# A change to a kernel

A Trainium2 kernel in raw Bass. Each change is traced through the code before it is run; then its result is given, and at the end why.

## The inputs

From the reference program:

~~~python
D_MODEL = 2048
BATCH = 1
SEQ = 256
DEPTH = 1
GRID_W = 64
CTX_LEN = 256
N_MIXERS = 3
N_MOD = 6
EPS = 1e-6
NEG_INF = -1e30
D_FF = 5632
FFN_CONV = 3
CHUNK = 128
A_WIDTH = 2 * D_MODEL
A_GROUPS = 16
NA_HEADS = 16
NA_HEAD_DIM = D_MODEL // NA_HEADS
NA_KH_MAX = 8
NA_KW = 16
RNN_WIDTH = D_MODEL
RNN_HEADS = 16
RNN_HEAD_DIM = RNN_WIDTH // RNN_HEADS
RNN_CONV = 4
RG_C = 8.0
N_A_LAYERS = (DEPTH + N_MIXERS - 1) // N_MIXERS
N_B_LAYERS = (DEPTH + N_MIXERS - 2) // N_MIXERS
N_C_LAYERS = (DEPTH + N_MIXERS - 3) // N_MIXERS
DEPTH_2 = 2
CHUNK_2 = 64
N_META = 16
ROPE_THETA = 500000.0
NORM_EPS = 1e-5
N_A_LAYERS_2 = DEPTH_2 // 2
N_B_LAYERS_2 = DEPTH_2 - N_A_LAYERS_2
A_HEADS = 8
A_HEAD_DIM = D_MODEL // (2 * A_HEADS)
A_ROT = A_HEAD_DIM // 4
A_QBLOCK = 128
B_HEAD_DIM = 64
B_Q_HEADS = D_MODEL // B_HEAD_DIM
B_KV_HEADS = 4
B_GROUP = B_Q_HEADS // B_KV_HEADS
B_ROT = B_HEAD_DIM // 4
WINDOW = 128
WINDOW_CHUNKS = WINDOW // CHUNK_2
_drawn_inputs = setup_inputs
def setup_inputs(seed=0):
    out = dict(first_inputs(seed))
    for name, value in second_inputs(seed + 1).items():
        if name != "x":
            out[name + "_2"] = value
    return out
def setup_inputs(seed=0):
    import zlib
    import numpy as np
    out = dict(_drawn_inputs(seed))
    spreads = {}
    factors = {'ffn_conv_b': 3.44,
     'a_norm_2': 3.418,
     'a_lambda_q2_2': 3.05,
     'a_subln_2': 6.989,
     'kv_norm_2': 8.0,
     'b_norm_2': 8.0,
     'b_sinks_2': 8.0,
     'final_norm_2': 2.751}
    for name, (base, spread) in spreads.items():
        noise = np.random.default_rng([zlib.crc32(name.encode()), seed]).standard_normal(out[name].shape)
        drawn = base * np.exp(spread * noise) if base else spread * noise
        out[name] = jnp.asarray(drawn.astype(out[name].dtype))
    for name, factor in factors.items():
        out[name] = (out[name] * factor).astype(out[name].dtype)
    return out
~~~

## The kernel

This version passes the check below. Parts that the changes do not touch are left out, as marked.

~~~python
from contextlib import ExitStack
import concourse.bass as bass
from concourse import mybir
F32 = mybir.dt.float32
F32R = mybir.dt.float32r
ALU = mybir.AluOpType
ACT = mybir.ActivationFunctionType
AX = mybir.AxisListType
P = 128
D = 2048
T = 256
NM = 16
L = T + NM
KT = D // P
# ... lines 15 to 22 left out
BLK = ((0, 128), (128, 16), (144, 128))
# ... lines 24 to 34 left out
G_GATE = G_A + 12
G_AOUT = G_GATE + 4
G_KV = G_AOUT + 4
G_B = G_KV + 1
# ... lines 39 to 57 left out
KB = 1024
BASE = 16512
O_RAW, O_HI, O_LO = BASE, BASE + 32 * KB, BASE + 48 * KB
O_XT = BASE + 64 * KB
O_V = BASE + 98 * KB
O_W = BASE + 130 * KB
O_ACC = BASE + 164 * KB
O_H = BASE + 180 * KB
O_ADA = BASE + 196 * KB
O_S = BASE + 204 * KB
def at(G, t):
    return G + t // 8, t % 8
# ... lines 70 to 77 left out
F_PART_AT = {10: (0, 0, 64), 16: (1, 1, 64), 17: (0, 2, 80), 22: (2, 3, 64), 23: (1, 4, 80), 28: (3, 5, 64),
# ... lines 79 to 81 left out
B_SCALE = (52, 53, 54)
Y_TURN_AT = (11, 19, 27, 33)
B_TURN_AT = (13, 21, 29, 35)
B_IN_AT = {}
# ... lines 86 to 91 stand in the diff
    return x[:, c0:c0 + 2 * (P + NM)].rearrange("p (b q) -> p b q", q=P + NM)[:, :, 0:P]
def tiles_at(t, first):
    return range(6) if t == first else range(2 * t - 4, 2 * t - 2) if 4 < t < 10 else ()
class Own:
    def __init__(self, eng, sem, base=0):
        self.eng, self.sem, self.base, self.n = eng, sem, base, 0
# ... lines 98 to 101 left out
def units_before(G):
    return 8 * G - 64
def program(nc, a, out):
    with ExitStack() as ctx:
        sems = {}
        def sem(name):
            if name not in sems:
                sems[name] = ctx.enter_context(nc.semaphore(name))
            return sems[name]
        def place(name, shape, off, dt=F32):
            return nc.alloc_sbuf_tensor_at(name, shape, dt, offset=off)
        raw = place("raw", [P, 4, 2, 2, 512], O_RAW)
        rawv = place("rawv", [P, 4, D], O_RAW)
        whi = place("whi", [P, 4, 2, 512], O_HI, F32R)
        wlo = place("wlo", [P, 4, 2, 512], O_LO, F32R)
        xth = place("xth", [P, KT, T], O_XT, F32R)
        xtl = place("xtl", [P, KT, T], O_XT + 17408, F32R)
        xmh_ = place("xmh_", [P, KT * L + NM], O_XT, F32R)
        xml_ = place("xml_", [P, KT * L + NM], O_XT + 17408, F32R)
        xmh, xml = (x[:, 0:KT * L].rearrange("p (k q) -> p k q", q=L) for x in (xmh_, xml_))
        v = place("v", [P, 8, 2, 512], O_V)
        ush = place("ush", [P, 32, T], O_V, F32R)
        usl = place("usl", [P, 32, T], O_W, F32R)
# ... lines 125 to 143 left out
        dg = place("dg", [P, 3, P], O_V + 21 * KB)
# ... lines 145 to 177 left out
        tabB = place("tabB", [P, 2, L], O_V + 8704)
# ... lines 179 to 185 left out
        rb_b = place("rb_b", [P, 2, P], O_ACC + 12 * KB)
# ... lines 187 to 195 left out
        ident = place("ident", [P, P], O_S)
        ones = place("ones", [P, P], O_S + 512)
        cols = place("cols", [P, 114], O_S + 1024)
# ... lines 199 to 214 left out
        ps = ctx.enter_context(nc.psum_tensor("ps", [P, 8, 512], F32))
        C_C, C_G0, C_G1, C_AN, C_KVN, C_BN = (slice(16 * i, 16 * i + 16) for i in range(6))
        C_BS, C_SUB = 96, 112
        ld = [sem(f"slab{i}_loaded") for i in range(4)]
        ada_used = sem("ada01_used")
        hi_ready, lo_ready, unit_used = sem("hi_ready"), sem("lo_ready"), sem("unit_used")
# ... lines 221 to 231 left out
        def _(sp):
            def slab(G, q, w, k, col):
                if isinstance(G, int) and G == G_IN:
                    sp.wait_ge(ada_used, 4 * (G - 1) + q + 1)
                else:
                    sp.wait_ge(lo_ready, units_before(G) - 8 + 2 * q + 2)
                dst = raw[:, q].rearrange("p u k n -> p (u k) n")
                sp.dma_start(dst, tiles(w)[k][:, :, bass.ds(col, 512)]).then_inc(ld[q], 16)
# ... lines 240 to 243 left out
            for j in range(2):
                for i0, loop in (((0, False), (1, True)) if j == 0 else ((0, True),)):
                    def four(i):
                        for q in range(4):
# ... lines 248 to 250 left out
                            sp.dma_start(rawv[:, q], src).then_inc(ld[q], 16)
# ... lines 252 to 294 left out
        def _(pool):
            pool.memset(ident[:, :], 0.0).then_inc(sem("pool_own"), 1)
            pool.memset(ones[:, :], 1.0).then_inc(sem("const_ready"), 1)
# ... lines 298 to 321 left out
            def rsqrt(name, cin, cout, w, scale, eps, parts=P):
                x, y = st[0:parts, cin:cin + w], st[0:parts, cout:cout + w]
                pool.tensor_scalar(x, x, scale, eps, ALU.mult, ALU.add).then_inc(sem("rs1"), 1)
# ... lines 325 to 342 left out
            pool.wait_ge(sem("dg"), DG_AT["n2"])
# ... lines 344 to 374 left out
        def _(act):
            def load(dst, src, name):
                act.dma_start(dst, src).then_inc(sem(name), 16)
            def cast(G, r, first=False):
                if r % 2 == 0:
                    act.wait_ge(ld[r // 2], G * 16 + 16)
# ... lines 381 to 394 stand in the diff
                    if b:
                        act.wait_ge(sem("ss_" + name), b)
                    act.activation(junk[0:w, :], src, ACT.Square,
                                   accum_out=st[0:w, cin + b:cin + b + 1]).then_inc(sem("ss_" + name), 1)
            def part(name, n, srcs, i, col=64):
                nb = len(srcs)
                for b, src in enumerate(srcs):
# ... lines 402 to 407 left out
                    act.activation(junk_out, src[:, bass.ds(n * 512, 512)].rearrange("p (o n) -> p o n", o=1),
                                   ACT.Square, accum_out=st[0:w, bass.ds(n * nb + (col + b), 1)])\
                       .then_inc(sem("part"), 1)
            def spread(name, t, dests, first=4):
                for k in tiles_at(t, first):
                    act.wait_ge(sem("nt"), TILES0[name] + k + 1)
                    for e, (n, xh, gain, shift) in enumerate(dests):
# ... lines 415 to 418 left out
                        if shift is None:
                            hi = act.activation(dst, src, ACT.Copy, scale=gain[:, k:k + 1])
                        else:
                            if k > 1:
                                act.wait_ge(sem("nl"), TILES0[name] + k - 1)
                            act.activation(ntmp[:, k % 2, 0:n], src, ACT.Identity, bias=shift[:, k:k + 1],
                                           scale=gain[:, k:k + 1])
                            hi = act.activation(dst, src, ACT.Identity, bias=shift[:, k:k + 1], scale=gain[:, k:k + 1])
                        hi.then_inc(sem("nh"), 1)
# ... lines 428 to 439 left out
            def v_out(c, par):
                act.wait_ge(unit_used, c * 8 + 8)
# ... lines 442 to 467 left out
            def u_out(c, par):
                act.wait_ge(unit_used, c * 8 + 72)
# ... lines 470 to 478 left out
            def u_chunk(c, par, first=False, last=False):
                for r in range(8):
# ... lines 481 to 492 left out
                    if r == 6:
                        act.wait_ge(sem("ws_turned"), c + 1)
                        act.wait_ge(sem("rs"), RS_AT["v"])
                        for tok in range(2):
                            act.activation(wsc[:, tok].rearrange("p g q -> p (g q)"), ps[:, 6, 0:256], ACT.Copy,
                                           scale=st[:, 12 + tok:13 + tok]).then_inc(sem("wsc_ready"), 1)
# ... lines 499 to 537 left out
            def taps(y, bank, blk, fsem):
                for n in range(4):
                    act.activation(y[:, n], ps[:, bank + n, 0:T], ACT.Identity, bias=cw[:, 3, bass.ds(blk + n, 1)],
                                   scale=cw[:, 1, bass.ds(blk + n, 1)]).then_inc(sem(fsem), 1)
            def value_out(F):
                act.wait_ge(unit_used, units_of(F) + 16)
                taps(yv, 4, F * 4 + 44, "yv_ready")
            def h_out(F, f):
                act.wait_ge(sem("hs_done"), F + 1)
                act.activation(hth[:, bass.ds(f * 4, 4), :], hs[:, :, :], ACT.Copy).then_inc(sem("hth_ready"), 1)
            def a_in(t):
                if t in F_PART_AT:
                    n, i, col = F_PART_AT[t]
# ... lines 551 to 555 left out
                if t - 4 in A_TURN_AT:
                    k = A_TURN_AT.index(t - 4)
                    act.wait_ge(sem("nt"), TILES0["a"] + k + 1)
                    act.activation(token_cols(xmh_, k * L), token_cols(ps[:, 4 + k % 3, :], 0), ACT.Copy, scale=again[:, k:k + 1])\
                       .then_inc(sem("nh"), 1)
                if t == 14:
                    act.wait_ge(sem("meta_gained"), 1)
                    act.activation(xmh[:, :, P:P + NM], mt[:, :, :], ACT.Copy).then_inc(sem("meta_high"), 1)
            for p, ((f0, nf), (gu, gd)) in enumerate(zip(FPARTS, G_FFN)):
                ubase = units_before(gu) - 16 * f0
                units_of = lambda F, ub=ubase: F * 16 + ub
                def pair(f, first=False):
                    F = f + f0
                    for t in range(16):
# ... lines 570 to 573 left out
                        if t == 11:
                            act.wait_ge(unit_used, units_of(F) + 8)
# ... lines 576 to 611 left out
            def banks_out(n, G, func, dst, done):
                for c in range(4):
                    if c < 3:
                        act.wait_ge(bank_done, n * 3 + (c + 1))
                    else:
                        act.wait_ge(unit_used, units_before(G))
# ... lines 618 to 636 left out
            def group_act(j, t, before=True):
                if t == 1:
# ... lines 639 to 641 left out
                    act.activation(qt[:, :, :], qs[:, :, :], ACT.Copy).then_inc(sem("qk_moved"), 1)
                    act.activation(kt_[:, :, :], ks[:, :, :], ACT.Copy).then_inc(sem("qk_moved"), 1)
# ... lines 644 to 652 left out
            def heads(j, items=True, before=True):
                for t in range(24):
# ... lines 655 to 668 left out
                    cast(*at(G_A + j * 3, t))
# ... lines 670 to 674 left out
            def gate_out(g):
                for c in range(4):
                    act.wait_ge(sem("bank_read"), (12 + g) * 4 + (c + 1))
                    act.activation(gth[:, c, :], g2[:, c, :], ACT.Tanh, scale=0.5).then_inc(sem("gth_ready"), 1)
            def oth_out(g):
                act.wait_ge(sem("g_prod"), g + 1)
                act.activation(oth[:, 4 * g:4 * g + 4, :], g2[:, :, :], ACT.Copy).then_inc(sem("oth_ready"), 1)
            for t in range(40):
# ... lines 683 to 691 left out
                cast(*at(G_GATE, t))
            def y_out(j):
                banks_out(16 + j, G_AOUT + (j + 1), ACT.Copy, yt, "bank_read")
            for t in range(8, 40):
                if t % 8 == 3:
                    y_out(t // 8 - 1)
                if t in B_PART_AT:
                    j = B_PART_AT.index(t)
                    act.wait_ge(sem("y_added"), 3 * j + 3)
# ... lines 701 to 714 stand in the diff
                    act.wait_ge(sem("b_max"), n + 1)
                    act.activation(st[:, 136:140], st[:, 132:136], ACT.Exp).then_inc(sem("b_sexp"), 1)
                    for i in range(4):
                        act.activation(eb_[:, i, 0:nk], sb_[:, i, 0:nk], ACT.Exp, bias=st[:, 128 + i:129 + i],
                                       accum_out=st[:, 140 + i:141 + i]).then_inc(sem("b_exp"), 1)
                for n in quads(t, 6):
                    act.wait_ge(sem("b_wturned"), n + 1)
                    for kb in range(2 + n // 2 % 2):
                        w = BLK[kb][1]
                        cp = act.activation(wtb[0:w, kb], ps[0:w, TURN_BANK[kb], :].rearrange("p (i q) -> p i q", q=P),
                                            ACT.Copy)
                    cp.then_inc(sem("b_wt"), 1)
                for n in quads(t, 7):
# ... lines 728 to 730 left out
                    act.activation(rr[:, :, :], ps[:, 2, 256:512].rearrange("p (k q) -> p k q", q=P),
                                   ACT.Copy).then_inc(sem("rr_ready"), 1)
            def pair_out(n, func, dst, done):
                for tok in range(2):
                    if tok == 0:
                        act.wait_ge(sem("pair_done"), n + 1)
                    else:
                        act.wait_ge(unit_used, units_before(G_B + n + 1))
                    r = B_SCALE[2 * tok]
                    act.activation(dst[:, tok, :], ps[:, tok + (4 if n == 0 else 0), :], func, scale=st[:, r:r + 1])\
                       .then_inc(sem(done), 1)
            def gate_out(j):
                for b in range(2):
# ... lines 744 to 749 stand in the diff
                    act.wait_ge(unit_used, units_before(G_KV + 1))
                    act.activation(kk[:, :, :], ps[:, 0:4, 0:L], ACT.Copy).then_inc(sem("kk_raw"), 1)
                    load(tabq[:, :, :, :], a["tab_q"], "tabq_loaded")
                    load(sinkb[:, :], a["b_sinks_2"].broadcast_to([P, 32]), "tabq_loaded")
# ... lines 754 to 760 stand in the diff
                if t % 8 == 3 and t > 8:
                    n = t // 8 - 1
                    if n < 4:
                        act.wait_ge(sem("kd_ready"), 64)
                        pair_out(n, ACT.Copy, qx, "pair_read")
# ... lines 766 to 768 left out
                if t - 4 in Q_TURN_AT:
                    j = Q_TURN_AT.index(t - 4)
                    act.wait_ge(sem("q_turned"), j + 1)
                    for tok in range(2):
                        cp = act.activation(qtb[:, j, :, tok * P:tok * P + P],
                                            ps[:, 5 + tok, :].rearrange("p (k q) -> p k q", q=P), ACT.Copy)
                    cp.then_inc(sem("qtb_ready"), 1)
                if t % 8 == 6 and t > 40:
                    j = t // 8 - 5
# ... lines 778 to 788 stand in the diff
                    if r == 5:
                        act.wait_ge(sem("resid_b"), j * 2)
                        part("z", j - 1, [h[:, 0], h[:, 1]], j - 1)
                    cast(G_BOUT + j, r)
            act.wait_ge(sem("resid_b"), 8)
            part("z", 3, [h[:, 0], h[:, 1]], 3)
        @block.vector
        def _(dve):
            def lo(G, r):
# ... lines 798 to 810 stand in the diff
                    dve.wait_ge(ada_step, k * 2 + (half - 1))
                y = acc[:, slot, half * 1024:half * 1024 + 1024]
                dve.scalar_tensor_tensor(out=y, in0=ada[:, half], scalar=ccol[:, bass.ds(kt, 1)], in1=y,
                                         op0=ALU.mult, op1=ALU.add).then_inc(ada_step, 1)
            def total(name, outs, col=64, end=None):
                nb = outs.shape[1]
                dve.wait_ge(sem("part"), PART_AT[name] + 4 * nb if end is None else end)
                dve.tensor_reduce(outs, st[:, col:col + 4 * nb].rearrange("p (n b) -> p b n", b=nb), AX.X,
                                  ALU.add).then_inc(sem("ss_" + ("a" if col == 80 else name)), 1)
            def diagonals(name, cols_widths):
                dve.wait_ge(sem("rs"), RS_AT[name])
                for i, (c, w) in enumerate(cols_widths):
                    d = dve.tensor_scalar(dg[0:w, i, 0:w], ident[0:w, 0:w], st[0:w, c:c + 1], None, ALU.mult)
                d.then_inc(sem("dg"), 1)
            def spread(name, t, dests, first=4):
                m = len(dests)
                for k in tiles_at(t, first):
                    dve.wait_ge(sem("nh"), TILES0[name] + m * (k + 1))
                    for e, (n, xh, xl, gain, shift) in enumerate(dests):
# ... lines 830 to 833 left out
                        if shift is None:
                            low = dve.scalar_tensor_tensor(out=dst, in0=src, scalar=gain[:, k:k + 1], in1=hi,
                                                           op0=ALU.mult, op1=ALU.subtract)
                        else:
                            low = dve.tensor_tensor(dst, ntmp[:, k % 2, 0:n], hi, ALU.subtract)
                        low.then_inc(sem("nl"), 1)
            own = Own(dve, sem("dve_own"))
            dve.wait_ge(sem("ccol_ready"), 1)
            for j in range(2):
                def four(i, j):
                    for q in range(4):
                        dve.wait_ge(ld[q], i * 16 + (64 * j + 16))
# ... lines 846 to 858 left out
                if j == 0:
# ... lines 860 to 862 left out
                    dve.tensor_tensor(again[:, :], fcol[:, :], cols[:, C_AN], ALU.mult).then_inc(sem("cols_ready"), 1)
# ... lines 864 to 898 left out
            def us_lo(c):
                dve.wait_ge(sem("ush_ready"), c * 2 + 2)
                for tok in range(2):
                    dve.tensor_tensor(usl[:, bass.ds(c * 4, 4), tok * P:tok * P + P],
                                      ps[:, 6 + tok, :].rearrange("p (k q) -> p k q", q=P),
                                      ush[:, bass.ds(c * 4, 4), tok * P:tok * P + P].bitcast(F32),
                                      ALU.subtract).then_inc(sem("usl_ready"), 1)
# ... lines 906 to 934 left out
            for n in range(4):
                for t in range(16):
# ... lines 937 to 954 left out
                    if n and t == 3:
                        dve.wait_ge(unit_used, units_before(G_OUT) + 16 * n)
# ... lines 957 to 966 left out
            dve.wait_ge(unit_used, units_before(G_OUT + 8))
# ... lines 968 to 978 left out
            def side_taps(y, bank, blk, ysem, F, done):
# ... lines 980 to 995 left out
            def h_lo(F, f):
                dve.wait_ge(sem("hth_ready"), F + 1)
                dve.tensor_tensor(htl[:, bass.ds(f * 4, 4), :], hs[:, :, :], hth[:, bass.ds(f * 4, 4), :].bitcast(F32),
                                  ALU.subtract).then_inc(sem("htl_ready"), 1)
# ... lines 1000 to 1005 left out
            def a_in(t):
                if t in GAINED_AT:
                    gained(*GAINED_AT[t])
                if t - 4 in A_TURN_AT:
                    k = A_TURN_AT.index(t - 4)
                    dve.wait_ge(sem("nh"), TILES0["a"] + k + 1)
                    dve.scalar_tensor_tensor(out=token_cols(xml_, k * L), in0=token_cols(ps[:, 4 + k % 3, :], 0),
                                             scalar=again[:, k:k + 1], in1=token_cols(xmh_, k * L).bitcast(F32),
                                             op0=ALU.mult, op1=ALU.subtract).then_inc(sem("nl"), 1)
# ... lines 1015 to 1019 left out
                if t == 16:
                    dve.wait_ge(sem("meta_high"), 1)
                    dve.tensor_tensor(xml[:, :, P:P + NM], mt[:, :, :], xmh[:, :, P:P + NM].bitcast(F32),
                                      ALU.subtract).then_inc(sem("meta_low"), 1)
            for p, ((f0, nf), (gu, gd)) in enumerate(zip(FPARTS, G_FFN)):
                def pair(f, first=False):
                    F = f + f0
                    for t in range(16):
                        if first and p and t == 3:
                            dve.wait_ge(unit_used, units_before(gu))
# ... lines 1030 to 1050 left out
                for t in range(8 * nf):
# ... lines 1052 to 1056 left out
                    if n and r == 3:
                        dve.wait_ge(unit_used, units_before(gd) + 2 * nf * n)
# ... lines 1059 to 1066 left out
            def a_setup(t):
                if t == 3:
                    dve.wait_ge(unit_used, units_before(G_A))
# ... lines 1070 to 1098 left out
            def scaled_out(n, G, dst):
                for c in range(4):
                    if c < 3:
                        dve.wait_ge(bank_done, n * 3 + (c + 1))
                    else:
                        dve.wait_ge(unit_used, units_before(G))
# ... lines 1105 to 1119 left out
            def item_dve(t, j, items=True, before=True):
# ... lines 1121 to 1148 left out
                for i, back in due(t, 10, items, before):
                    c0, w = BLK[i % 3]
# ... lines 1151 to 1185 left out
            def otl_out(g):
                dve.wait_ge(sem("oth_ready"), g + 1)
                dve.tensor_tensor(otl[:, 4 * g:4 * g + 4, :], g2[:, :, :], oth[:, 4 * g:4 * g + 4, :].bitcast(F32),
                                  ALU.subtract).then_inc(sem("g_done"), 1)
            for t in range(40):
# ... lines 1191 to 1205 left out
                lo(*at(G_GATE, t))
            dve.wait_ge(sem("x2_ready"), 2)
            def y_add(j):
                dve.wait_ge(sem("y_turned"), j + 1)
                for b, (c0, w) in enumerate(BLK):
# ... lines 1211 to 1213 left out
            own4 = Own(dve, sem("dve_own_b"))
            for t in range(8, 40):
                if t in Y_ADD_AT:
# ... lines 1217 to 1238 stand in the diff
                own4(dve.tensor_tensor(kt1[:, :, :], kk[:, 0:2, :], tabB[:, 0:1, :].broadcast_to([P, 2, L]), ALU.mult))
                dve.wait_ge(sem("rotb"), 1)
                own4(dve.tensor_tensor(kt2[:, :, :], ps[:, 2:4, 0:L], tabB[:, 1:2, :].broadcast_to([P, 2, L]), ALU.mult))
                dve.tensor_tensor(kk[:, 0:2, :], kt1[:, :, :], kt2[:, :, :], ALU.add).then_inc(sem("kk_ready"), 1)
                dve.wait_ge(sem("tabq_loaded"), 32)
            qv = qx[:, :, :].rearrange("p t (h d) -> p t h d", d=BH)
            def quad_dve(t):
                for n in quads(t, 4):
# ... lines 1247 to 1252 left out
                    own6(dve.scalar_tensor_tensor(out=s, in0=ps[:, 4:8, 0:nk], scalar=BH ** -0.5,
                                                  in1=maskB[:, tok:tok + 1, 0:nk].broadcast_to([P, 4, nk]),
# ... lines 1255 to 1258 left out
                    dve.tensor_tensor(st[:, 132:136], sink, st[:, 124:128], ALU.subtract).then_inc(sem("b_max"), 1)
                for n in quads(t, 5):
# ... lines 1261 to 1266 left out
                    own6(dve.reciprocal(rb[:, :, :], st[:, 144:148].unsqueeze(2).broadcast_to([P, 4, BH])))
# ... lines 1268 to 1276 left out
            def rope_q(j, tok):
                own5 = Own(dve, sem("qrope_own"), j * 6 + tok * 3)
                own5(dve.tensor_tensor(rta[:, :, :], qv[:, tok, :, 0:16],
                                       tabq[:, tok, 0:1, :].broadcast_to([P, 8, 16]), ALU.mult))
                dve.tensor_tensor(rtb[:, :, 0:8], qv[:, tok, :, 8:16],
                                  tabq[:, tok, 1:2, 0:8].broadcast_to([P, 8, 8]), ALU.mult)
                own5(dve.tensor_tensor(rtb[:, :, 8:16], qv[:, tok, :, 0:8],
                                       tabq[:, tok, 1:2, 8:16].broadcast_to([P, 8, 8]), ALU.mult))
                own5(dve.tensor_tensor(qv[:, tok, :, 0:16], rta[:, :, :], rtb[:, :, :], ALU.add))
            def gb(j):
                if j:
                    dve.wait_ge(sem("obh_ready"), j)
                for b in range(2):
                    if b == 0:
                        dve.wait_ge(sem("pair_done"), j + 5)
                    else:
                        dve.wait_ge(unit_used, units_before(G_B + j + 5))
                    dve.tensor_tensor(gb2[:, b, :].rearrange("p (c q) -> p c q", q=T),
                                      ps[:, b, :].rearrange("p (c q) -> p c q", q=T),
                                      rb_b[:, :, :].rearrange("p (o b) q -> p o (b q)", o=1).broadcast_to([P, 2, T]),
# ... lines 1297 to 1302 left out
            def gb_times(j):
                dve.wait_ge(sem("gb_silu"), j * 2 + 2)
                dve.wait_ge(sem("b_o"), 4 * j + 4)
                y = gb2[:, :, :].rearrange("p b (c q) -> p (b c) q", q=T)
                dve.tensor_tensor(y, y, ob[:, 4 * j:4 * j + 4, :], ALU.mult).then_inc(sem("gb_prod"), 1)
            def ob_lo(j):
                dve.wait_ge(sem("obh_ready"), j + 1)
                dve.scalar_tensor_tensor(
                    out=obl[:, 4 * j:4 * j + 4, :], in0=gb2[:, :, :].rearrange("p b (c q) -> p (b c) q", q=T), scalar=0.5,
# ... lines 1312 to 1317 stand in the diff
                    token_factors()
                if t == 7:
                    rope_k()
                n = t // 8 - 1
# ... lines 1322 to 1330 left out
                    quad_dve(t)
                if n >= 4 and t % 8 == 4:
                    gb_silu(n - 4)
# ... lines 1334 to 1344 stand in the diff
                        dve.wait_ge(unit_used, units_before(G_BOUT + j))
                        residual(j - 1, (j - 1) % 2, None, "resid_b", 0)
                    lo(G_BOUT + j, r)
            dve.wait_ge(unit_used, units_before(G_BOUT + 4))
# ... lines 1349 to 1356 left out
        def _(pe):
            def tok_unit(G, r, xh, xl, k0, bank, first, last, chunk=None, step=P):
                pe.wait_ge(lo_ready, units_before(G) + (r + 1))
                for tok in range(2):
                    if first and chunk and chunk > 1:
                        pe.wait_ge(sem("pair_read"), chunk * 2 + tok - 1)
                    for i in range(2):
                        xs = [x[:, k0 + i, tok * step:tok * step + P] for x in (xh, xl)]
                        for n, (x, w) in enumerate(((0, whi), (0, wlo), (1, whi))):
                            mm = pe.matmul(ps[:, bank + tok, :], xs[x], w[:, r % 4, i, :],
# ... lines 1367 to 1369 left out
                mm.then_inc(unit_used, 1)
            def chan_unit(G, r, xh, xl, n_tok, bank, first, last, chunk=None, counted=False, resid=None):
                pe.wait_ge(lo_ready, units_before(G) + (r + 1))
                for c in range(4):
# ... lines 1374 to 1377 left out
                    for i in range(2):
                        ws = [w[:, r % 4, i, c * P:c * P + P] for w in (whi, wlo)]
                        for n, (w, x) in enumerate(((0, xh), (0, xl), (1, xh))):
                            mm = pe.matmul(ps[:, bank + c, 0:n_tok], ws[w], x[:, 2 * r + i, 0:n_tok],
# ... lines 1382 to 1384 left out
                mm.then_inc(unit_used, 1)
            def turned_tile(name, k):
                if k == 0:
                    pe.wait_ge(sem("dg"), DG_AT[name])
                steps = 1 + (name == "b")
                if k >= 4:
                    pe.wait_ge(sem("nl" if name in "ab" else "nh"), TILES0[name] + steps * (k - 3))
# ... lines 1392 to 1398 left out
            def normed(name, r):
# ... lines 1400 to 1402 left out
                pe.wait_ge(sem("nl"), TILES0[name] + (1 + (name == "b")) * (2 * r + 2))
# ... lines 1404 to 1418 left out
            pe.transpose(ps[:, 2, 0:16], crows[:, :], ident[0:16, 0:16]).then_inc(sem("c_turned"), 1)
            pe.wait_ge(sem("rows_loaded"), 16 * 9)
            pe.transpose(ps[:, 0, 0:96], rows[0:96, 0, :], ident[0:96, 0:96])
            pe.transpose(ps[:, 0, 96:130], rows[0:34, 1, :], ident[0:34, 0:34]).then_inc(sem("cols_turned"), 1)
# ... lines 1423 to 1515 left out
            def turned_a(t):
                if t in A_TURN_AT:
                    k = A_TURN_AT.index(t)
                    pe.wait_ge(sem("resid_f"), 18 + k // 4 * 2)
                    if k >= 3:
                        pe.wait_ge(sem("nl"), TILES0["a"] + k - 2)
# ... lines 1522 to 1569 left out
            def item_pe(t, j, items=True, before=True):
# ... lines 1571 to 1601 left out
                for i, back in due(t, 0, items, before):
# ... lines 1603 to 1606 left out
                    for e in range(2):
                        mm = pe.matmul(ps[:, 4 + e, 0:nk], qt[:, 2 * pair + e, c0:c0 + P],
                                       kt_[:, 2 * pair + e, k0:k0 + nk], start=True, stop=True)
                    mm.then_inc(sem("a_scores"), 1)
            def heads(j, items=True, before=True):
                for t in range(24):
# ... lines 1613 to 1615 left out
                    if not items and t < 8:
                        pe.wait_ge(sem("nl"), TILES0["a"] + 2 * t + 2)
                    if not items and t == 14:
                        pe.wait_ge(sem("nlam"), 1)
                        pe.matmul(ps[:, 7, 0:1], ones[0:1, :], st[0:1, 119:120], start=True, stop=True)
                        pe.wait_ge(sem("dg"), DG_AT["a"])
                        for d, (c0, w) in enumerate(BLK):
                            mm = pe.matmul(ps[:, 5, c0:c0 + w], ones[0:w, :], dg[0:w, d, 0:w], start=True, stop=True)
                        mm.then_inc(sem("rb_turned"), 1)
                    chunk = None if isinstance(j, int) and j * 3 + t // 8 == 0 else j * 3 + t // 8
                    chan_unit(*at(G_A + j * 3, t), xmh, xml, L, 0, t % 8 == 0, t % 8 == 7, chunk, True,
# ... lines 1627 to 1633 left out
            for t in range(40):
# ... lines 1635 to 1638 left out
                if t < 32:
                    chan_unit(*at(G_GATE, t), xmh, xml, L, 0, t % 8 == 0, t % 8 == 7, 12 + t // 8, True)
                else:
                    if t % 2 == 0:
                        pe.wait_ge(sem("g_done"), (t - 32) // 2 + 1)
                    chan_unit(*at(G_GATE, t), oth, otl, L, 0, t % 8 == 0, t % 8 == 7, 12 + t // 8, True)
            def y_turn(j):
                if not isinstance(j, int) or j:
                    pe.wait_ge(sem("y_added"), j * 3)
                pe.wait_ge(sem("bank_read"), j * 4 + 68)
                for b, (c0, w) in enumerate(BLK):
# ... lines 1650 to 1655 stand in the diff
                    pe.wait_ge(sem("nl"), TILES0["b"] + 4 * j)
                    y_turn(j)
                if t in B_TURN_AT:
                    j = B_TURN_AT.index(t)
                    pe.wait_ge(sem("y_added"), 3 * j + 3)
                    pe.wait_ge(sem("nl"), TILES0["b"] + 4 * j)
                    for k in range(4 * j, 4 * j + 4):
                        for src, c0, w in ((h[:, 0], 0, P), (hm[:, :], P, NM), (h[:, 1], P + NM, P)):
                            mm = pe.transpose(ps[:, 4 + k % 4, c0:c0 + w], src[0:w, k * P:k * P + P], ident[0:w, 0:w])
                    mm.then_inc(sem("nt"), 4)
                if t < 32:
# ... lines 1667 to 1677 stand in the diff
                pe.wait_ge(sem("tabB_loaded"), 32)
                for i in range(2):
                    mm = pe.matmul(ps[:, 2 + i, 0:L], rotB[:, :], kk[:, i, :], start=True, stop=True)
# ... lines 1681 to 1687 stand in the diff
            def quad_pe(t):
                for n in quads(t, 2):
                    tok = n // 2 % 2
                    if n:
                        pe.wait_ge(sem("b_o"), n)
                    pe.wait_ge(sem("b_exp"), n * 4 + 4)
                    for kb in range(2 + tok):
                        kc, w = BLK[kb]
                        for i in range(4):
                            mm = pe.transpose(ps[0:w, TURN_BANK[kb], i * P:i * P + P], eb_[:, i, kc:kc + w], ident[:, :])
                    mm.then_inc(sem("b_wturned"), 1)
                for n in quads(t, 3):
# ... lines 1700 to 1708 left out
                    for k in range(2):
                        mm = pe.matmul(ps[:, 2, 256 + k * P:256 + k * P + P],
                                       rb[:, 2 * k:2 * k + 2, :].rearrange("p e d -> p (e d)"), ident[:, :],
# ... lines 1712 to 1722 left out
            def gate_unit(t):
                chunk, r = t // 8, t % 8
                pe.wait_ge(lo_ready, units_before(G_B) + (t + 1))
                for c in range(4):
                    if r == 0 and c % 2 == 0:
                        pe.wait_ge(sem("pair_read"), chunk * 2 + c // 2 - 1)
                    y = ps[:, c // 2, c % 2 * T:c % 2 * T + T].rearrange("p (b q) -> p b q", q=P)
                    for i in range(2):
                        ws = [w[:, r % 4, i, c * P:c * P + P] for w in (whi, wlo)]
                        for n, (w, x) in enumerate(((0, xmh_), (0, xml_), (1, xmh_))):
                            mm = pe.matmul(y, ws[w], token_cols(x, (2 * r + i) * L), start=r + c % 2 + i + n == 0,
# ... lines 1734 to 1736 left out
                mm.then_inc(unit_used, 1)
            def turn(src, done):
                for tok in range(2):
                    for i in range(4):
# ... lines 1741 to 1750 stand in the diff
                if t == Q_TURN_AT[0]:
                    pe.wait_ge(sem("kk_ready"), 1)
                    pe.wait_ge(sem("vb_ready"), 1)
                quad_pe(t)
# ... lines 1755 to 1759 left out
                elif t < 64:
                    tok_unit(*at(G_B, t), xmh, xml, 2 * (t % 8), 0 if t > 7 else 4, t % 8 == 0, t % 8 == 7, t // 8, P + NM)
                else:
                    if t % 2 == 0:
                        pe.wait_ge(sem("obl_ready"), t % 8 // 2 + 1)
                    tok_unit(*at(G_B, t), obh, obl, 2 * (t % 8), 0, t % 8 == 0, t % 8 == 7, t // 8)
# ... lines 1766 to 1774 left out
def rope_constants():
# ... lines 1776 to 1795 left out
    for i, b in enumerate(XB):
        c0 = BLK[b][0]
# ... lines 1798 to 1814 left out
~~~

## The check

Each version is built for the chip and then run in the instruction-level simulator with its race detector on. The run must end, and the outputs must be finite and agree with the reference within bounds. A version can fail by a data race, a semaphore race, a deadlock, NaN or inf, wrong values, a read of memory that it has not written, or a refusal by the build. The simulator fills memory that was never written with NaN and refuses most reads of bytes that still belong to an earlier tile.

## Change 1, to the kernel above

~~~diff
--- before.py
+++ after.py
@@ -86,6 +86,7 @@
 for _j, _t in enumerate(B_TURN_AT):
     _t += 3 + (_j < 3)
     B_IN_AT[_t], B_IN_AT[_t + 1] = (4 * _j, 4 * _j + 1), (4 * _j + 2, 4 * _j + 3)
+B_AGAIN_AT = {r + 1: (2 * r, 2 * r + 1) for r in range(8)}
 Y_ADD_AT = (14, 22, 30, 36)
 B_PART_AT = (15, 23, 31, 37)
 def token_cols(x, c0):
@@ -381,14 +382,6 @@
                 if not first:
                     act.wait_ge(unit_used, units_before(G) + (r - 3))
                 act.activation(whi[:, r % 4], raw[:, r // 2, r % 2], ACT.Copy).then_inc(hi_ready, 1)
-            def cast_gained(G, r, gain):
-                if r % 2 == 0:
-                    act.wait_ge(ld[r // 2], G * 16 + 16)
-                act.wait_ge(unit_used, units_before(G) + (r - 3))
-                for i in range(2):
-                    c = act.activation(whi[:, r % 4, i], raw[:, r // 2, r % 2, i], ACT.Copy,
-                                       scale=gain[:, 2 * r + i:2 * r + i + 1])
-                c.then_inc(hi_ready, 1)
             def sums(name, srcs, cin):
                 for b, src in enumerate(srcs):
                     w = src.shape[0]
@@ -701,14 +694,12 @@
                     part("b", j, [h[:, 0], hm[0:NM], h[:, 1]], j)
                 for k in B_IN_AT.get(t, ()):
                     act.wait_ge(sem("nt"), TILES0["b"] + k // 4 * 4 + 4)
-                    act.activation(xmh[:, k, :], ps[:, 4 + k % 4, 0:L], ACT.Copy).then_inc(sem("nh"), 1)
+                    act.activation(xmh[:, k, :], ps[:, 4 + k % 4, 0:L], ACT.Copy, scale=cols[:, 64 + k:65 + k])\
+                       .then_inc(sem("nh"), 1)
                 if t == 36:
                     load(tabB[:, :, :], a["tab_b"], "tabB_loaded")
                     load(rotB[:, :], a["rot_b"], "tabB_loaded")
-                if t < 32:
-                    cast(*at(G_AOUT, t))
-                else:
-                    cast_gained(G_KV, t - 32, cols[:, C_KVN])
+                cast(*at(G_AOUT, t))
             def quad_act(t):
                 for n in quads(t, 4):
                     nk = (144, L)[n // 2 % 2]
@@ -744,6 +735,11 @@
                     act.wait_ge(sem("pair_read"), 2 * j + 8 + b + 1)
                     act.activation(gb1[:, b, :], gb2[:, b, :], ACT.Tanh, scale=0.5).then_inc(sem("gb_ready"), 1)
             for t in range(72):
+                for k in B_AGAIN_AT.get(t, ()):
+                    act.wait_ge(sem("turned_again"), k // 2 + 1)
+                    act.activation(token_cols(xmh_, k * L),
+                                   ps[:, 6 + k // 2 % 2, k % 2 * T:k % 2 * T + T].rearrange("p (b q) -> p b q", q=P),
+                                   ACT.Copy, scale=cols[:, 80 + k:81 + k]).then_inc(sem("bxh_ready"), 1)
                 if t == 0:
                     act.wait_ge(sem("rs"), RS_AT["b"])
                 if t == 3:
@@ -754,7 +750,7 @@
                 if t == 7:
                     act.wait_ge(sem("vb_turned"), 1)
                     for b, (c0, w) in enumerate(BLK):
-                        bank, col = ((6, 0), (6, 256), (7, 0))[b]
+                        bank, col = ((1, 0), (1, 256), (0, 0))[b]
                         r = B_SCALE[b]
                         cp = act.activation(vb[0:w, b, :], ps[0:w, bank, col:col + 256], ACT.Copy, scale=st[0:w, r:r + 1])
                     cp.then_inc(sem("vb_ready"), 1)
@@ -778,11 +774,7 @@
                     act.wait_ge(sem("gb_prod"), j + 1)
                     act.activation(obh[:, 4 * j:4 * j + 4, :], gb2[:, :, :].rearrange("p b (c q) -> p (b c) q", q=T),
                                    ACT.Copy, scale=0.5).then_inc(sem("obh_ready"), 1)
-                if t < 64:
-                    G, r = at(G_B, t)
-                    cast_gained(G, r, cols[:, C_BN])
-                else:
-                    cast(*at(G_B, t))
+                cast(*at(G_B, t))
             load(bcastz[:, :], a["final_norm_2"].rearrange("(o n) -> o n", o=1).broadcast_to([P, D]), "bcast_loaded")
             with act.Fori(1, 4) as j:
                 for r in range(8):
@@ -798,13 +790,6 @@
                 dve.wait_ge(hi_ready, units_before(G) + (r + 1))
                 dve.tensor_tensor(wlo[:, r % 4], raw[:, r // 2, r % 2], whi[:, r % 4].bitcast(F32),
                                   ALU.subtract).then_inc(lo_ready, 1)
-            def lo_gained(G, r, gain):
-                dve.wait_ge(hi_ready, units_before(G) + (r + 1))
-                for i in range(2):
-                    low = dve.scalar_tensor_tensor(out=wlo[:, r % 4, i], in0=raw[:, r // 2, r % 2, i],
-                                                   scalar=gain[:, 2 * r + i:2 * r + i + 1],
-                                                   in1=whi[:, r % 4, i].bitcast(F32), op0=ALU.mult, op1=ALU.subtract)
-                low.then_inc(lo_ready, 1)
             def ada_add(k, kt, half, slot):
                 dve.wait_ge(al[half], k * 16 + 16)
                 if not isinstance(k, int) or k:
@@ -1217,22 +1202,20 @@
                     y_add(Y_ADD_AT.index(t))
                 for k in B_IN_AT.get(t, ()):
                     dve.wait_ge(sem("nh"), TILES0["b"] + k + 1)
-                    dve.tensor_tensor(xml[:, k, :], ps[:, 4 + k % 4, 0:L], xmh[:, k, :].bitcast(F32), ALU.subtract)\
+                    dve.scalar_tensor_tensor(out=xml[:, k, :], in0=ps[:, 4 + k % 4, 0:L], scalar=cols[:, 64 + k:65 + k],
+                                             in1=xmh[:, k, :].bitcast(F32), op0=ALU.mult, op1=ALU.subtract)\
                        .then_inc(sem("nl"), 1)
                 if t == 33:
                     own4(dve.memset(maskB[:, :, :], 0.0))
                     for p0, p1, c0, c1, b in ((0, 64, 64, 128, 0), (0, 64, 208, L, 1), (64, 128, 0, 64, 1)):
                         own4(dve.memset(maskB[p0:p1, b, c0:c1], NEG))
-                if t < 32:
-                    lo(*at(G_AOUT, t))
-                else:
-                    lo_gained(G_KV, t - 32, cols[:, C_KVN])
+                lo(*at(G_AOUT, t))
             total("b", st[:, 48:51])
             def token_factors():
                 dve.wait_ge(sem("rb_spread"), 1)
                 dve.wait_ge(sem("tabB_loaded"), 32)
-                dve.tensor_copy(rb_b[:, :, :], token_cols(ps[:, 7, :], 0))
-                own4(dve.tensor_tensor(tabB[:, :, :], tabB[:, :, :], ps[:, 7:8, 0:L].broadcast_to([P, 2, L]), ALU.mult))
+                dve.tensor_copy(rb_b[:, :, :], token_cols(ps[:, 0, :], 0))
+                own4(dve.tensor_tensor(tabB[:, :, :], tabB[:, :, :], ps[:, 0:1, 0:L].broadcast_to([P, 2, L]), ALU.mult))
             def rope_k():
                 dve.wait_ge(sem("kk_raw"), 1)
                 dve.wait_ge(sem("tabB_loaded"), 32)
@@ -1312,6 +1295,13 @@
                     in1=obh[:, 4 * j:4 * j + 4, :].bitcast(F32), op0=ALU.mult, op1=ALU.subtract)\
                    .then_inc(sem("obl_ready"), 1)
             for t in range(72):
+                for k in B_AGAIN_AT.get(t, ()):
+                    dve.wait_ge(sem("bxh_ready"), k + 1)
+                    dve.scalar_tensor_tensor(
+                        out=token_cols(xml_, k * L),
+                        in0=ps[:, 6 + k // 2 % 2, k % 2 * T:k % 2 * T + T].rearrange("p (b q) -> p b q", q=P),
+                        scalar=cols[:, 80 + k:81 + k], in1=token_cols(xmh_, k * L).bitcast(F32),
+                        op0=ALU.mult, op1=ALU.subtract).then_inc(sem("bxl_ready"), 1)
                 if t == 2:
                     diagonals("b", ((52, P), (53, NM), (54, P)))
                 if t == 5:
@@ -1334,11 +1324,7 @@
                     gb_times(n - 4)
                 if t % 8 == 7 and t > 40:
                     ob_lo(t // 8 - 5)
-                if t < 64:
-                    G, r = at(G_B, t)
-                    lo_gained(G, r, cols[:, C_BN])
-                else:
-                    lo(*at(G_B, t))
+                lo(*at(G_B, t))
             for j in range(1, 4):
                 for r in range(8):
                     if r == 3:
@@ -1650,6 +1636,17 @@
                     for i in range(4):
                         mm = pe.transpose(ps[0:w, 4 + b, i * P:i * P + P], yt[:, i, c0:c0 + w], ident[:, :])
                 mm.then_inc(sem("y_turned"), 1)
+            def turn_again(t):
+                if 0 <= t + 3 < 8:
+                    r = t + 3
+                    pe.wait_ge(sem("nl"), 64)
+                    if r > 1:
+                        pe.wait_ge(sem("bxl_ready"), 2 * r - 2)
+                    for k in (2 * r, 2 * r + 1):
+                        for b in range(2):
+                            c0 = k % 2 * T + b * P
+                            mm = pe.transpose(ps[:, 6 + r % 2, c0:c0 + P], h[:, b, k * P:k * P + P], ident[:, :])
+                    mm.then_inc(sem("turned_again"), 1)
             for t in range(8, 40):
                 if t in Y_TURN_AT:
                     j = Y_TURN_AT.index(t)
@@ -1667,11 +1664,13 @@
                     chan_unit(*at(G_AOUT, t), oth, otl, L, 0, t % 8 == 0, t % 8 == 7, t // 8 + 16, True)
                 else:
                     pe.wait_ge(sem("nl"), TILES0["b"] + 2 * (t - 32) + 2)
+                    turn_again(t - 40)
                     chan_unit(G_KV, t - 32, xmh, xml, L, 0, t == 32, t == 39, 20)
             def spread_factors():
+                pe.wait_ge(sem("kk_raw"), 1)
                 pe.wait_ge(sem("dg"), DG_AT["b"])
                 for d, (c0, w) in enumerate(BLK):
-                    mm = pe.matmul(ps[:, 7, c0:c0 + w], ones[0:w, :], dg[0:w, d, 0:w], start=True, stop=True)
+                    mm = pe.matmul(ps[:, 0, c0:c0 + w], ones[0:w, :], dg[0:w, d, 0:w], start=True, stop=True)
                 mm.then_inc(sem("rb_spread"), 1)
             def kv_turn():
                 pe.wait_ge(sem("kk_raw"), 1)
@@ -1681,7 +1680,7 @@
                 mm.then_inc(sem("rotb"), 1)
                 pe.wait_ge(sem("dve_own_b"), 5)
                 for b, (c0, w) in enumerate(BLK):
-                    bank, col = ((6, 0), (6, 256), (7, 0))[b]
+                    bank, col = ((1, 0), (1, 256), (0, 0))[b]
                     for i in range(2):
                         mm = pe.transpose(ps[0:w, bank, col + i * P:col + i * P + P], kk[:, 2 + i, c0:c0 + w], ident[:, :])
                 mm.then_inc(sem("vb_turned"), 1)
@@ -1741,10 +1740,15 @@
                         mm = pe.transpose(ps[:, 5 + tok, i * P:i * P + P], src[:, tok, i * P:i * P + P], ident[:, :])
                 mm.then_inc(sem(done), 1)
             for t in range(72):
+                turn_again(t)
+                if t < 8:
+                    pe.wait_ge(sem("bxl_ready"), 2 * t + 2)
                 if t == 1:
                     spread_factors()
                 if t == 3:
                     kv_turn()
+                if t == 8:
+                    pe.wait_ge(sem("vb_ready"), 1)
                 if t == QUAD_AT[0]:
                     pe.wait_ge(sem("vb_ready"), 1)
                     pe.wait_ge(sem("kd_ready"), 64)
~~~

### Trace

1. Hunks in order.
 - `B_AGAIN_AT`: key r+1 maps to tiles 2r and 2r+1, so keys 1..8.
 - `cast_gained` and `lo_gained` are removed. `cast`/`lo` replace them for G_KV and G_B.
 - The `B_IN_AT` copies to `xmh`/`xml` gain `cols[:, 64+k]`.
 - ACT and DVE get a second fill of the token columns of `xmh_`/`xml_` from banks 6 and 7, with `cols[:, 80+k]` and semaphores `turned_again`, `bxh_ready`, `bxl_ready`.
 - The `vb` transposes and copy move from banks 6, 7 to banks 1, 0.
 - `token_factors` and `spread_factors` move from bank 7 to bank 0, with a new `kk_raw` wait.
 - PE gets `turn_again`, a `bxl_ready` wait for t < 8, and a `vb_ready` wait at t == 8.

2. Does the replaced cast count the same slabs? `at(G_AOUT, t)` for t = 32..39 gives G_AOUT+4 = G_KV (`G_KV = G_AOUT + 4`) and r = t-32. `cast` keeps the printed waits of the removed helper: `ld[r // 2]` at `G * 16 + 16`, then `unit_used` at r-3. Each unit still increments `hi_ready` and `lo_ready` once. Closed.

3. Are the gains right? `C_KVN` is 64..79 and `C_BN` is 80..95, the same columns the weights took. Unit r multiplied weight tile 2r+i by gain 2r+i; now x tile 2r+i carries it. K and V get the kv gain on all 272 columns. G_B then reads only token columns: `tok_unit` starts at 0 and 144, and `gate_unit` goes through `token_cols`. `h` transposed is what the original `xmh` held for tokens. The low part is gain times source minus high, by `op0=ALU.mult, op1=ALU.subtract`. Values agree.

4. Bounds: `token_cols(xmh_, 15*272)` slices 4080..4368, and the tensor is 16*272+16 = 4368 wide. It writes two runs of 128, so the meta columns stay. DVE has one PSUM tensor input; `cols` and `xmh_` both start at partition 0. The operands are legal.

5. First trips of `turn_again`. PE at t = 37, 38, 39 calls r = 0, 1, 2, and the second loop's t = 0..4 calls r = 3..7. At t = 37, `pe.wait_ge(sem("nl"), 64)` needs every "b" tile low. The last of them are at `B_IN_AT[38]` and `[39]`. Can ACT and DVE get there with PE stopped before unit 5? ACT's cast at t = 38 needs three G_KV units; five are done. The copies at t = 39 precede that trip's cast. So the lows finish. The definition of `TILES0` is left out. The G_KV wait reaches `TILES0["b"] + 16`, which fits 64 if three norms of 16 tiles come before. That constant is not settled by the printed text.

6. At t = 39, r = 2 waits `bxl_ready >= 2`, which comes from DVE's second loop at t = 1. Is that a cycle? DVE needs `total("b")`, then `lo(G_B, 0)`. ACT's t = 0 needs `rs` from Pool and five G_KV units. PE stopped before unit 7 has done seven. ACT at t = 1 needs `turned_again >= 1`, given at PE t = 37. Its cast needs six units. DVE then does k = 0, 1 and PE goes on. Pool's lines for `rs` are left out; its visible input, `ss_b`, follows the parts at t = 37. No cycle shows.

7. Middle trips. PE at t with r = t+3 waits `2r-2 = 2t+4`, set by DVE at t+2. DVE and ACT reach t+2 after the cast of t+1, which needs t-2 units of G_B; PE has done t. At t = 1 PE waits `bxl_ready >= 6` (DVE t = 3), then `spread_factors` waits `kk_raw`. ACT gives that at t = 3, after `turned_again >= 3` from PE t = 39 and all eight G_KV units. Satisfied.

8. At PE t = 3, `kv_turn` waits `dve_own_b >= 5`: four memsets plus the `tabB` product at DVE t = 5. DVE gets there after `bxh_ready >= 10`, hence ACT t = 5, hence `turned_again >= 5`, given at PE t = 1. ACT's cast at t = 4 needs one unit, already done. No cycle.

9. Last trips. PE t = 4, r = 7, waits 12 from DVE t = 6. PE t = 7 waits 16 from DVE t = 8, which needs ACT t = 8. ACT t = 7 waits `vb_turned` from PE t = 3. DVE t = 7 runs `rope_k`, which needs `rotb` (PE t = 3) and `tabq_loaded` (issued at ACT t = 3). Then PE t = 8 waits `vb_ready`, set at ACT t = 7. All are reachable.

10. Is `xmh` overwritten while G_KV still reads it? Tiles 0..5 belong to units 0..2. Their overwrites wait for `turned_again` 1..3, incremented by PE at t = 37..39, after those units. The Trainium skill's TensorE page says matmuls complete in program order. Tiles 6..15 wait on transposes issued after unit 7. The earlier `nl >= 64` wait also puts DVE's first reads before these writes. G_B unit t waits `bxl_ready >= 2t+2`, exactly tiles 2t and 2t+1. Closed.

11. Banks 6, 7: r writes `6 + r % 2` and waits for 2r-2 lows, which covers both tiles of r-2. The older B_IN reads of these banks end with `nl >= 64`. The later `turn` into banks 5 and 6 comes after PE's `bxl_ready >= 16`. `tok_unit` for t < 8 uses banks 4, 5, also after `nl >= 64`.

12. Banks 0, 1: `kk_raw` closes ACT's read of banks 0..3 before `spread_factors` writes bank 0. `dve_own_b >= 5` closes DVE's reads before the `vb` transposes. `vb_ready` closes ACT's copy before chunk 1 writes banks 0, 1 at t = 8, where `chunk > 1` gives no `pair_read` wait. Closed.

13. ACT against DVE in one bank: tiles 2r and 2r+1 share a bank. `bxh_ready` for the even tile lets DVE read columns 0..255 while ACT reads 256..511. No line orders those two reads. The Trainium skill's PSUM page counts even two reads by different engines in one bank and quadrant as a collision on the chip. B_IN used a bank per tile, so this overlap is new. There are no conflicting bytes and no write; whether the simulator reports a read against a read is not settled by the printed lines.

14. `h` is stable during `turn_again`: PE itself waited `y_added` 12 at t = 35, and the only later writes to `h` in the printed lines, the `resid_b` residuals, come after the G_BOUT units start. No names are left over from the removed helpers in the printed lines.

15. Weighing: ordering, counts and values close. The riskiest new access is the overwrite of `xmh` tiles 0..5 while G_KV is still running, closed by `act.wait_ge(sem("turned_again"), k // 2 + 1)`. What remains is the read-read bank sharing of step 13, possible under a strict bank check, and the unseen `TILES0` constant. A pass is the likelier forecast, with a bank conflict next.

Verdict before the run: it passes the check (chance of passing: 69 in 100).

### Result

The version failed with a data race.

~~~text
PsumBankConflict: PSUM bank conflict (core 0): DVE READ(ps) and the earlier Activation READ(ps) both use PSUM bank 6, partitions 0-31, and nothing orders them: the earlier instruction is Activation instruction #1211 and engine DVE is only synchronized with Activation instructions through #1210.
Prior Instruction I-4417 : ACT Activation wait:S[turned_again]>=1 out=[dt.float32r@xmh__55_set+272:[[4368, 128], [144, 2], [1, 128]]] in=[dt.float32@ps_set+3328:[[4096, 128], [1, 256]], 0, dt.float32@cols_133_set+81:[[114, 128], [1, 1]], 0] func=ActivationFunctionType.Copy  update:S[bxh_ready]++1
Current Instruction I-8446 : DVE TensorScalarPtr wait:S[bxh_ready]>=1 out=[dt.float32r@xml__56_set:[[4368, 128], [144, 2], [1, 128]]] in=[dt.float32@ps_set+3072:[[4096, 128], [1, 256]], dt.float32@cols_133_set+80:[[114, 128], [1, 1]], dt.float32@xmh__55_set:[[4368, 128], [144, 2], [1, 128]]] op0=AluOpType.mult reverse0=False op1=AluOpType.subtract reverse1=False apply_transpose=False is_tensor_scalar_addr=False is_scalar_tensor_tensor=True is_tensor_tensor_scan=False negate_second_output=False  update:S[bxl_ready]++1
~~~

## Trying a fix

Step 13 found this fault. Activation #1211 copies tile 1 from bank 6 (`ps_set+3328`), while DVE's I-8446 reads tile 0 there (`ps_set+3072`) after `bxh_ready` >= 1, which covers only #1210. DVE must wait for both copies of the pair, on every trip.

~~~diff
--- before.py
+++ after.py
@@ -1297,5 +1297,5 @@
             for t in range(72):
                 for k in B_AGAIN_AT.get(t, ()):
-                    dve.wait_ge(sem("bxh_ready"), k + 1)
+                    dve.wait_ge(sem("bxh_ready"), k // 2 * 2 + 2)
                     dve.scalar_tensor_tensor(
                         out=token_cols(xml_, k * L),
~~~

ACT issues both copies of a pair after one `turned_again` wait, so a count of 2r+2 adds no cycle and puts both reads of the bank before either DVE read. Before ACT reads that bank for pair r+2, PE waits for pair r's two lows, which closes the other direction. The alternate bank keeps neighbouring pairs apart. The counts end at 16. The risk left is a second fault, hidden until now, in the moved banks 0 and 1 or in left-out lines. Chance of passing: 84 in 100.

The patched version passed the check.

The pass confirms that the `bxh_ready` wait closes the reported conflict, and shows no second fault behind it; the patched version was not run on a chip. The patch cures the fault. It gives up the overlap of DVE's even-tile read with ACT's odd-tile copy; the copies and gains of the change stay. The same wait serves all eight pairs, so no other printed place needs mending.

## Why change 1 failed

The deciding rule is on the Trainium skill's PSUM page, and the checker's message applies it: two engines may not access one bank and quadrant at once, reads against reads and disjoint columns included. On a chip, an actual overlap raises `PSUM_COLLISION` and mostly gives readers wrong data.

Before the change there was no second fill of the token columns from PSUM: the gains were applied to the weights from `raw` in SBUF.

The trace in hindsight. Step 13 found the exact pair and the rule, then set it aside: "whether the simulator reports a read against a read is not settled by the printed lines". The check lists a data race among its failures, and the skill page counts read against read as a collision. Nothing printed exempted two reads, so the unordered pair should have decided the forecast.

The step itself had the contrast at hand: in `B_IN_AT` tile k sits alone in bank `4 + k % 4`, so `nh` at k + 1 covers ACT's read of that bank for the tile. The new fill kept a count per tile with two tiles in a bank.

Step 15's "ordering, counts and values close" contradicts step 13, and "possible under a strict bank check" ranks a plain missing order as doubtful. It also names the overwrite of `xmh` as the riskiest new access, although step 10 had closed that one and step 13 had left its own open. Step 5 was right to leave the 64 open: `2 * (t - 32) + 2` reaches 16, so 64 is the last "b" tile only if `TILES0["b"]` is 48, and `TILES0` is not printed.

To carry over. When a change packs two tiles into one PSUM bank and two engines read them in turn, check that every access of one engine to that bank and quadrant is ordered, before or after, against every access of the other. A wait that covers only the read of the same tile leaves the other tile's read unordered.
